# A change to a kernel

A Trainium2 kernel in Tile for eight cores. Each change is traced through the code before it is run; then its result is given, and at the end why.

## The inputs

From the reference program:

~~~python
D_MODEL = 1024
BATCH = 1
SEQ = 512
DEPTH = 2
EPS = 1e-6
N_BRANCH = 3
BRANCH_W = 1024
W_A = BRANCH_W
LRU_BLOCKS = 4
LRU_BLOCK = W_A // LRU_BLOCKS
CONV_W = 4
LRU_C = 8.0
W_B = BRANCH_W
RWKV_HEAD = 64
RWKV_HEADS = W_B // RWKV_HEAD
DECAY_LORA = 64
ICLR_LORA = 64
RWKV_GN_EPS = 64e-5
W_C = BRANCH_W
RET_HEADS = 4
RET_HEAD = W_C // RET_HEADS
RET_CHUNK = 128
ROPE_BASE = 10000.0
RET_GN_EPS = 1e-5
B_COLS = 4 * W_B + DECAY_LORA + ICLR_LORA
C_COLS = 4 * W_C
OFF_GA = W_A
OFF_B = 2 * W_A
OFF_C = OFF_B + B_COLS
OFF_M = OFF_C + C_COLS
N_IN = OFF_M + N_BRANCH * D_MODEL
kernel_name = "hybrid_rglru_rwkv7_retention_gated_merge"
_drawn_inputs = setup_float32
def setup_float32(seed: int = 0) -> dict:
    key = jax.random.key(0)
    ks = jax.random.split(key, 22)
    f32 = jnp.float32
    nrm = lambda k, shp: jax.random.normal(k, shp, f32)
    a_c = jax.random.uniform(ks[8], (DEPTH, W_A), f32, 0.9, 0.999)
    a_base = a_c ** (1.0 / LRU_C)
    return {
        "x": nrm(ks[0], (BATCH, SEQ, D_MODEL)),
        "norm_w": 1.0 + 0.02 * nrm(ks[1], (DEPTH, D_MODEL)),
        "w_in": nrm(ks[2], (DEPTH, D_MODEL, N_IN)) * D_MODEL ** -0.5,
        "b_merge": 0.02 * nrm(ks[3], (DEPTH, N_BRANCH * D_MODEL)),
        "conv_w": nrm(ks[4], (DEPTH, CONV_W, W_A)) * CONV_W ** -0.5,
        "conv_b": 0.02 * nrm(ks[5], (DEPTH, W_A)),
        "lru_gate_w": nrm(ks[6], (DEPTH, 2, LRU_BLOCKS, LRU_BLOCK, LRU_BLOCK)) * LRU_BLOCK ** -0.5,
        "lru_gate_b": 0.02 * nrm(ks[7], (DEPTH, 2, W_A)),
        "lru_lambda": jnp.log(a_base) - jnp.log1p(-a_base),
        "shift_mu": jax.random.uniform(ks[9], (DEPTH, B_COLS), f32),
        "decay_w0": jax.random.uniform(ks[10], (DEPTH, W_B), f32, -6.0, -1.0),
        "decay_w2": nrm(ks[11], (DEPTH, DECAY_LORA, W_B)) * 0.5 * DECAY_LORA ** -0.5,
        "iclr_a0": 0.1 * nrm(ks[12], (DEPTH, W_B)),
        "iclr_a2": nrm(ks[13], (DEPTH, ICLR_LORA, W_B)) * ICLR_LORA ** -0.5,
        "k_k": 0.85 + 0.05 * nrm(ks[14], (DEPTH, W_B)),
        "k_a": 1.0 + 0.05 * nrm(ks[15], (DEPTH, W_B)),
        "r_k": 0.1 * nrm(ks[16], (DEPTH, RWKV_HEADS, RWKV_HEAD)),
        "lnx_w": 1.0 + 0.02 * nrm(ks[17], (DEPTH, W_B)),
        "lnx_b": 0.02 * nrm(ks[18], (DEPTH, W_B)),
        "w_branch": nrm(ks[19], (DEPTH, N_BRANCH, BRANCH_W, D_MODEL)) * BRANCH_W ** -0.5,
        "w_out": nrm(ks[20], (DEPTH, D_MODEL, D_MODEL)) * D_MODEL ** -0.5,
        "final_norm_w": 1.0 + 0.02 * nrm(ks[21], (D_MODEL,)),
    }
def setup_float32(seed=0):
    import zlib
    import numpy as np
    out = dict(_drawn_inputs(seed))
    spreads = {}
    factors = {'b_merge': 8.0,
     'lru_gate_b': 41.992,
     'decay_w2': 6.686,
     'iclr_a0': 4.282,
     'k_k': 3.674,
     'k_a': 2.769,
     'lnx_w': 8.0,
     'lnx_b': 7.979,
     'final_norm_w': 7.553}
    for name, (base, spread) in spreads.items():
        noise = np.random.default_rng([zlib.crc32(name.encode()), seed]).standard_normal(out[name].shape)
        drawn = base * np.exp(spread * noise) if base else spread * noise
        out[name] = __import__('jax').numpy.asarray(drawn.astype(out[name].dtype))
    for name, factor in factors.items():
        out[name] = (out[name] * factor).astype(out[name].dtype)
    return out
def setup_inputs():
    return {k: jnp.asarray(v).astype(jnp.bfloat16) for k, v in setup_float32(0).items()}
~~~

## The kernel

This version passes the check below. Parts that the changes do not touch are left out, as marked.

~~~python
import math
import numpy as np
import ml_dtypes
import concourse.bass as bass
from concourse import mybir
BF = mybir.dt.bfloat16
F32 = mybir.dt.float32
I32 = mybir.dt.int32
A = mybir.ActivationFunctionType
O = mybir.AluOpType
ALL = ("core_a", "core_b", "hbm")
GROUPS = [list(range(8))]
D = 1024
L = 2
DB = {"hh", "S", "U0", "U1", "T0", "T1", "KR", "kh", "bb", "p_v", "p_r", "kp2", "EL", "em2", "PC", "p_k", "An", "tg", "thm0", "thm1", "thm2", "rkp", "sc", "kkn", "Vt", "tmB", "tmH", "Rr", "W1", "W2", "G", "Nn", "QT", "yb"}
NSEG = 2
T = 512 // NSEG
RT = T // 8
NT = T // 128
NU = 2 * NT
OFF_GA = 1024
OFF_B = 2048
OFF_C = OFF_B + 4224
OFF_M = OFF_C + 4096
DECAY_C = math.exp(-0.5)
MAGIC = 0x5F3759DF
# ... lines 27 to 51 left out
    def add(name, arr):
        nonlocal off
        cols[name] = (off, arr.shape[1])
        parts.append(arr.astype(np.float32))
        off += arr.shape[1]
# ... lines 57 to 83 left out
    def __init__(self):
        self.clk = dict(v=0.0, s=0.0, g=0.0, p=0.0, d=0.0)
        self.ready = {}
        self.fin = 0.0
        self.count = 0
    @staticmethod
    def key(ap):
        return ap.tensor.name
    def at(self, *aps):
        return max([0.0] + [self.ready.get(self.key(a), 0.0) for a in aps])
    def put(self, ap, t):
        self.ready[self.key(ap)] = t
        self.fin = max(self.fin, t)
    def engine(self, e, n):
        plan = self
# ... lines 99 to 124 left out
def kernel(tc, ins, outs):
# ... lines 126 to 133 left out
    plan = _Plan()
# ... lines 135 to 138 left out
    with es:
# ... lines 140 to 144 left out
        PB = {"f": 4, "rw": 4}
        def ptile(tag, shape=None, dt=F32):
            return ps_.tile(shape or [128, 512], dt, name=tag, tag=tag, bufs=PB[tag])
        def big(shape=None, dt=F32):
            return ptile("f", shape, dt)
        def sm(shape=None, dt=F32):
            return ptile("rw", shape, dt)
        def rt(shape=None, dt=F32):
            return ptile("f", shape, dt)
        def ro(shape=None, dt=F32):
            return ptile("f", shape, dt)
        def wk(name, shape=None, dt=BF, bufs=None):
            kw = {"bufs": bufs if bufs is not None else (2 if name in DB or name[:2] in ("sa", "xa") else 1)}
            return sp.tile(shape or [128, T], dt, name=name, tag=name, **kw)
        def dma(o, i, eng=None):
            if eng is None:
                plan.clk["d"] = max(plan.clk["d"], 2.0) + 1.46 * int(np.prod(o.shape)) / 131072
                plan.ready[plan.key(o)] = plan.clk["d"] + 2
            return (eng or nc.sync).dma_start(out=o, in_=i)
        xr = kp.tile([RT * NSEG, D], BF, name="xr", tag="xr")
        for sg in range(NSEG):
            dma(xr[sg * RT:(sg + 1) * RT, :], ins["x"][0, bass.ds(pid * RT + sg * T, RT), :])
        cst = kp.tile([128, cst_np.shape[1]], BF, name="cst")
        dma(cst[:, 0:514], cst_d[:, 0:514])
        def C(name):
            o, n = ccol[name]
            return cst[:, o:o + n]
        pnw = kp.tile([24, 128], BF, name="pnw")
        dma(pnw[0:16, :], ins["norm_w"][:, :].rearrange("l (k p) -> (l k) p", p=128), nc.scalar)
        dma(pnw[16:24, :], ins["final_norm_w"][:].rearrange("(k p) -> k p", p=128), nc.scalar)
        prm = kp.tile([128, 128], BF, name="prm")
# ... lines 176 to 178 left out
        pspec = []
        def addp(name, src, n=1, lay=True):
            nonlocal row
            if lay:
                for l in range(L):
                    pcol["%s%d" % (name, l)] = row + l * n
            else:
                pcol[name] = row
            tot = n * L if lay else n
            pspec.append((row, tot, src))
            row += tot
        own = bass.ds(pid * 128, 128)
        oth = bass.ds(mate * 128, 128)
        for nm, key in (("w0", "decay_w0"), ("a0", "iclr_a0"), ("kk", "k_k"), ("ka", "k_a")):
# ... lines 193 to 211 left out
        PD = []
# ... lines 213 to 215 left out
        W = []
        rmask = kp.tile([128, 512], BF, name="rmask")
        pend = []
        def hold(o, i_):
            pend.append((o, i_))
        def flush(n=None, dep=None):
            n = len(pend) if n is None else n
            for _ in range(min(n, len(pend))):
                o, i_ = pend.pop(0)
                if dep is not None:
                    plan.clk["d"] = max(plan.clk["d"], plan.clk["p"])
                d_ = dma(o, i_)
                if dep is not None:
                    tc.add_manual_dep(d_.ins, dep.ins.name, mybir.DependencyInfo(mybir.DependencyClass.Sync, mybir.DependencyReason.DATA), reason="pace loads")
        def early(l):
            d = {}
            wv = ins["w_in"][l].rearrange("(k p) n -> p k n", p=128)
            def ld(name, width, src, l=l):
                t = wp.tile([128, 8, width], BF, name="%s%d" % (name, l))
                hold(t[:], src)
                return t
            d["wl"] = ld("wl", 128, wv[:, :, OFF_B + 4096:OFF_B + 4224])
            for jn, nm in enumerate(["r", "k", "v", "g"]):
                pass
            d["k"] = ld("wk", 128, wv[:, :, bass.ds(OFF_B + 1024 + pid * 128, 128)])
            t = wp.tile([128, 128], BF, name="w2a2%d" % l)
            hold(t[0:64, :], ins["decay_w2"][l])
            hold(t[64:128, :], ins["iclr_a2"][l])
            d["w2a2"] = t
            if l == 0:
                hold(cst[:, 514:], cst_d[:, 514:])
            d["r"] = ld("wr", 128, wv[:, :, bass.ds(OFF_B + pid * 128, 128)])
            d["v"] = ld("wv", 128, wv[:, :, bass.ds(OFF_B + 2048 + pid * 128, 128)])
            d["g"] = ld("wg", 128, wv[:, :, bass.ds(OFF_B + 3072 + pid * 128, 128)])
            if l == 0:
                hold(rmask[:], ret_d[bass.ds(half, 1), :, :].rearrange("o p n -> p (o n)"))
            t = wp.tile([128, 2, 2, 128], BF, name="gw%d" % l)
            gsrc = ins["lru_gate_w"][l, :, 0]
            hold(t[:, 0], gsrc[:, bass.ds(par * 128, 128), :].rearrange("g p c -> p g c"))
            hold(t[:, 1], gsrc[:, bass.ds(128 - par * 128, 128), :].rearrange("g p c -> p g c"))
            d["gw"] = t
            W.append(d)
        def mid(l):
            d = W[l]
            wv = ins["w_in"][l].rearrange("(k p) n -> p k n", p=128)
            def ld2(name, width, src):
                t = wp.tile([128, 8, width], BF, name=name, tag=name)
                hold(t[:], src)
                return t
            d["rq"] = ld2("rq", 256, wv[:, :, bass.ds(OFF_C + half * 256, 256)])
            d["rk"] = ld2("rk", 256, wv[:, :, bass.ds(OFF_C + 1024 + half * 256, 256)])
            t = wp.tile([128, 8, 256], BF, name="rv", tag="rv")
            hold(t[:, :, 0:128], wv[:, :, bass.ds(OFF_C + 2048 + pid * 128, 128)])
            hold(t[:, :, 128:256], wv[:, :, bass.ds(OFF_C + 2048 + mate * 128, 128)])
            d["rv"] = t
            d["ga"] = ld2("ga", 128, wv[:, :, bass.ds(OFF_GA + pid * 128, 128)])
            d["xm"] = ld2("xm", 128, wv[:, :, bass.ds(mate * 128, 128)])
            d["xo"] = ld2("xo", 128, wv[:, :, bass.ds(pid * 128, 128)])
            d["rg"] = ld2("rg", 128, wv[:, :, bass.ds(OFF_C + 3072 + pid * 128, 128)])
        def late(l):
            d = W[l]
            wv = ins["w_in"][l].rearrange("(k p) n -> p k n", p=128)
            d["pm"] = []
            for n in range(3):
                t = wp.tile([128, 8, 128], BF, name="pm%d" % n, tag="pm%d" % n)
                hold(t[:], wv[:, :, bass.ds(OFF_M + n * 1024 + pid * 128, 128)])
                d["pm"].append(t)
            t = wp.tile([128, 24, 128], BF, name="wb", tag="wb")
            hold(t[:], ins["w_branch"][l].rearrange("n (k p) c -> p (n k) c", p=128))
            d["wb"] = t
            t = wp.tile([128, 8, 1024], BF, name="wo", tag="wo")
            hold(t[:], ins["w_out"][l].rearrange("(k p) c -> p k c", p=128))
            d["wo"] = t
        early(0)
        mid(0)
        late(0)
        flush(4)
        NR = RT * NSEG
        xT = kp.tile([128, 8, NR], F32, name="xT")
        for hb in range(2):
            pt = ro([128, 4, NR], BF)
            for k in range(4):
# ... lines 298 to 301 left out
        PN = kp.tile([128, 24], F32, name="PN")
        v.tensor_copy(PN[:], pt[:])
        def bc(ap, shape):
            return ap.to_broadcast(shape)
        def rsqrt(x, n, scale, add, mx, name, out_dt=BF, rep=0):
            xx = wk(name + "x", [128, n], F32)
            if mx is not None:
                v.tensor_scalar(xx[:], x, scale, mx, O.mult, O.max)
            else:
                v.tensor_scalar(xx[:], x, scale, add, O.mult, O.add)
            y = wk(name + "y", [128, n], F32)
            t_ = wk(name + "t", [128, n], F32)
            v.tensor_scalar(t_[:].bitcast(I32), xx[:].bitcast(I32), 1, None, O.arith_shift_right)
            v.tensor_scalar(y[:].bitcast(I32), t_[:].bitcast(I32), -1.0, float(MAGIC), O.mult, O.add)
            o = wk(name + "o", [128, n] if not rep else [128, n, rep], out_dt)
            f = 1.0
            for it in range(2):
                v.tensor_tensor(t_[:], y[:], y[:], O.mult)
                v.scalar_tensor_tensor(t_[:], t_[:], f * f, xx[:], O.mult, O.mult)
                if it == 0:
                    v.scalar_tensor_tensor(y[:], t_[:], 3.0, y[:], O.subtract, O.mult)
                    f = f * -0.5
                else:
                    v.tensor_scalar(t_[:], t_[:], 3.0, f * -0.5, O.subtract, O.mult)
                    if rep:
                        v.tensor_tensor(o[:], t_[:].unsqueeze(2).to_broadcast([128, n, rep]), y[:].unsqueeze(2).to_broadcast([128, n, rep]), O.mult)
                    else:
                        v.tensor_tensor(o[:], t_[:], y[:], O.mult)
            return o
        def allgather(dst, src, pat):
            cc, recv = opened[0], opened[1].pop(0)
            inc = cc.remote_dma_broadcast_einops(dst, src, remote_sem=recv, **pat)
            cc.wait_inc(recv, inc, acquire=[dst])
            plan.put(dst, plan.at(src) + (2.0 if "rearrange" in pat else 3.4))
        opened = [None, []]
        def opencc(outs_):
            @contextmanager
            def f():
                with tc.collective(replica_groups=GROUPS, shared_outs=outs_, sems=len(outs_)) as cc:
                    opened[0], opened[1] = cc, list(cc.sems)
                    yield
            return f()
        def norm_rows(sg):
            xs = xT[:, :, sg * RT:(sg + 1) * RT]
            sq = wk("rsq", [128, 8, RT])
            v.tensor_tensor(sq[:], xs, xs, O.mult)
            yield [sq]
            pp = ro([128, RT])
            for k in range(8):
                pe.matmul(pp[:], lhsT=C("ones"), rhs=sq[:, k, :], start=(k == 0), stop=(k == 7))
            rs = rsqrt(pp[:], RT, 1.0 / D, 1e-6, None, "rn", F32)
            tmp = wk("rtmp", [128, 8, RT], F32)
            v.tensor_tensor(tmp[:], xs, bc(rs[:].unsqueeze(1), [128, 8, RT]), O.mult)
            return tmp
        last = [None]
        def new_h():
            return gp.tile([128, 8, 8, RT], BF, name="hT", tag="hT", bufs=3)
        def send_h(l, sg, hT):
            tmp = yield from norm_rows(sg)
            hm = gp.tile([128, 8, RT], BF, name="hm", tag="hm")
            c0 = 8 * l
            last[0] = v.tensor_tensor(hm[:], tmp[:], bc(PN[:, c0:c0 + 8].unsqueeze(2), [128, 8, RT]), O.mult)
            allgather(hT[:], hm[:], dict(repeat="R p k t -> S p k R t"))
            return hT
        carry = [dict() for _ in range(L)]
        flags, H, owner, YT = {}, {}, [None], {}
        def stage(l, sg):
            hT = H[l, sg]
            bx = {}
            fl = flags[l, sg] = set()
            fp = flags.get((l, sg - 1))
            seq = l * NSEG + sg - 1
            fq = flags.get((seq // NSEG, seq % NSEG))
            def turn(name):
                while fq is not None and name not in fq:
                    yield None
            def after(*names):
                while fp is not None and not set(names) <= fp:
                    yield None
            def sends():
                while owner[0] != (l, sg):
                    yield None
            w = W[l]
            if l == 0 and sg == NSEG - 1:
                early(1)
            cy = carry[l]
            first = sg == 0
            t0 = sg * T
            def proj(wt, lo=0, al=None):
                p = (al or big)([128, T])
                for k in range(8):
                    mm = pe.matmul(p[:], lhsT=wt[:, k, lo:lo + 128], rhs=hT[:, k, :, :].rearrange("p r t -> p (r t)"), start=(k == 0), stop=(k == 7))
                if l == 0 and sg == NSEG - 1:
                    flush(1, mm)
                return p
            def shift(name, p, mu, omu):
                a = wk("sa", [128, T + 1], F32, bufs=3)
                hal = kp.tile([128, 1], F32, name="hal_%s%d" % (name, l)) if first else cy["hal" + name]
                cy["hal" + name] = hal
                if first:
                    v.memset(a[:, 0:1], 0.0)
                else:
                    v.tensor_copy(a[:, 0:1], hal[:])
                s.activation(a[:, 1:T + 1], p[:], A.Copy, scale=mu)
                o = wk("p_" + name)
                v.scalar_tensor_tensor(o[:], p[:], omu, a[:, 0:T], O.mult, O.add)
                if sg < NSEG - 1:
                    v.tensor_copy(hal[:], a[:, T:T + 1])
                return o
            def psh(nm, key, j):
                return shift(nm, proj(w[key], 0, sm if nm != "g" else big), pc("mu", l, j), px("omu", l, j))
            def spread(rn_, heads, al=sm):
                pb = al([128, T])
                for tt in range(NT):
                    if heads == 2:
                        lh = rn_[:, tt * 2:tt * 2 + 2, :].rearrange("p h c -> p (h c)")
                    else:
                        lh = bc(rn_[:, tt:tt + 1], [128, 128])
                    pe.matmul(pb[:, tt * 128:(tt + 1) * 128], lhsT=lh, rhs=C("ident"), start=True, stop=True)
                return pb
            def th_r():
                yield from turn("front")
                yield [w["wl"], hT]
                wla = shift("wl", proj(w["wl"], 0, sm), pc("muL", l), px("omuL", l))
                yield [w["k"], hT]
                kx = psh("k", "k", 1)
                tw = wk("tw", [64, T])
                s.activation(tw[:], wla[0:64, :], A.Tanh)
                yield [tw]
                z = sm([128, T])
                pe.matmul(z[:], lhsT=w["w2a2"][0:64, :], rhs=tw[:], start=True, stop=True)
                za = sm([128, T])
                pe.matmul(za[:], lhsT=w["w2a2"][64:128, :], rhs=wla[64:128, :], start=True, stop=True)
                thd = wk("thd", None, F32)
                s.activation(thd[:], z[:], A.Tanh, scale=0.5, bias=px("hw0", l))
                thA = wk("thA")
                s.activation(thA[:], za[:], A.Tanh, scale=0.5, bias=px("ha0", l))
                ldc = wk("ldc", None, F32)
                v.tensor_scalar(ldc[:], thd[:], -0.5 * DECAY_C, -0.5 * DECAY_C, O.mult, O.add)
                Lc = wk("Lc", None, F32)
                v.tensor_tensor_scan(Lc[:], C("rst"), ldc[:], 0.0, O.mult, O.add)
                EL = wk("EL", [128, NT, 130], BF)
# ... lines 444 to 448 left out
                PC = wk("PC", [128, NT], F32)
                s.activation(PC[:], Lc3[:, :, 127], A.Exp)
                ksq = wk("ksq")
                s.activation(ksq[:], kx[:], A.Square, scale=pc("kk", l))
                yield [ksq]
                pss = sm([128, NU])
                for tt in range(NT):
                    pe.matmul(pss[:, tt * 2:tt * 2 + 2], lhsT=ksq[:, tt * 128:(tt + 1) * 128], rhs=C("sel"), start=True, stop=True)
                rn = rsqrt(pss[:], NU, 1.0, None, 1e-24, "kn", rep=64)
                yield [rn]
                nb = spread(rn, 2)
                kkn = wk("kkn")
                v.scalar_tensor_tensor(kkn[:], kx[:], pc("kk", l), nb[:], O.mult, O.mult)
                KR = wk("KR", [128, NT, 2, 128])
                yield [w["r"], hT]
                rx = psh("r", "r", 0)
                r3 = lambda ap: ap.rearrange("p (n t) -> p n t", n=NT)
                v.tensor_tensor(KR[:, :, 0, :], r3(kkn[:]), EL[:, :, 1:129], O.mult)
                v.tensor_tensor(KR[:, :, 1, :], r3(rx[:]), EL[:, :, 2:130], O.mult)
                kka = wk("kka")
                v.scalar_tensor_tensor(kka[:], thA[:], 1.0, kkn[:], O.add, O.mult)
                bb = wk("bb")
                v.tensor_tensor(bb[:], kka[:], em2[:], O.mult)
                kf = wk("kf")
                v.tensor_scalar(kf[:], thA[:], pc("ka", l), px("ka2", l), O.mult, O.add)
                kp2 = wk("kp2")
                v.tensor_tensor(kp2[:], kx[:], kf[:], O.mult)
                kh = wk("kh")
                v.tensor_tensor(kh[:], kp2[:], em2[:], O.mult)
                yield [w["v"], hT]
                vx = psh("v", "v", 2)
                fl.add("front")
                yield None
                sc = wk("sc", [128, NU, 4, 128])
                An = wk("An", [128, NU, 128])
                for h in range(2):
                    hs = slice(64 * h, 64 * h + 64)
                    for tt in range(NT):
                        u = h * NT + tt
                        ts_ = slice(tt * 128, tt * 128 + 128)
                        yield None
                        pq = sm([128, 4, 128])
                        pe.matmul(pq[:, 0:2, :], lhsT=bb[hs, ts_], rhs=KR[hs, tt, :, :], start=True, stop=True)
                        pe.matmul(pq[:, 2:4, :], lhsT=kh[hs, ts_], rhs=KR[hs, tt, :, :], start=True, stop=True)
                        v.tensor_tensor(sc[:, u], pq[:], C("smask").rearrange("p (a b) -> p a b", a=4), O.mult)
                    yield None
                    pa = sm([128, NT, 128])
                    for tt in range(NT):
                        ts_ = slice(tt * 128, tt * 128 + 128)
                        pe.matmul(pa[:, tt, :], lhsT=KR[hs, tt, 0, :], rhs=bb[hs, ts_], start=True, stop=True)
                    v.tensor_tensor(An[:, h * NT:(h + 1) * NT, :], pa[:], bc(C("amask").unsqueeze(1), [128, NT, 128]), O.mult)
                tmB = wk("tmB", [128, NT, 128])
                tmH = wk("tmH", [128, NT, 128])
                Rr = wk("Rr", [128, 2, NT, 128])
                yield None
                ptr = sm([128, 3, NT, 128], BF)
                for tt in range(NT):
                    ts_ = slice(tt * 128, tt * 128 + 128)
                    pe.transpose(ptr[:, 0, tt, :], bb[:, ts_], C("ident"))
                    pe.transpose(ptr[:, 1, tt, :], kh[:, ts_], C("ident"))
                    pe.transpose(ptr[:, 2, tt, :], KR[:, tt, 0, :], C("ident"))
                s.copy(tmB[:], ptr[:, 0])
                s.copy(tmH[:], ptr[:, 1])
                for h in range(2):
                    s.copy(Rr[:, h, :, 0:64], ptr[:, 2, :, 64 * h:64 * h + 64])
                yield None
                pv = sm([128, NT, 128])
                for tt in range(NT):
                    pe.matmul(pv[:, tt, :], lhsT=vx[:, tt * 128:tt * 128 + 128], rhs=C("center"), start=True, stop=True)
# ... lines 518 to 526 left out
                U = wk("U0", shp)
# ... lines 528 to 536 left out
                    def odd(ap):
                        return ap.rearrange("p (b two c) -> p b two c", two=2, c=sz)[:, :, 1, :]
                    def even(ap):
                        return ap.rearrange("p (b two c) -> p b two c", two=2, c=sz)[:, :, 0, :]
                    def cols(tile_, par_):
                        return tile_[:].rearrange("p u (b two c) -> p (u b) two c", two=2, c=sz)[:, :, par_, :]
# ... lines 543 to 584 left out
                G = wk("G", [128, NT, 128])
# ... lines 586 to 594 left out
                QT = wk("QT")
                v.tensor_tensor(QT[:], pqt[:], KR[:, :, 1, :].rearrange("p n t -> p n t"), O.add) if False else v.tensor_tensor(r3(QT[:]), r3(pqt[:]), KR[:, :, 1, :], O.add)
                yb = wk("yb")
                for tt in range(NT):
# ... lines 599 to 602 left out
                    S = cy.get("S")
# ... lines 604 to 610 left out
                    if not (sg == NSEG - 1 and tt == NT - 1):
# ... lines 612 to 614 left out
                        else:
                            pst = sm([128, 128])
                            pe.matmul(pst[:], lhsT=G[:, tt, :], rhs=S[:], start=True, stop=True)
                            v.scalar_tensor_tensor(Sn[:], pst[:], PC[:, tt:tt + 1], Nn[:, tt, :], O.mult, O.add)
                        cy["S"] = Sn
# ... lines 620 to 623 left out
                yield [ysq]
                pvs = sm([128, NU])
                for tt in range(NT):
                    pe.matmul(pvs[:, tt * 2:tt * 2 + 2], lhsT=ysq[:, tt * 128:(tt + 1) * 128], rhs=C("sel"), start=True, stop=True)
                rv = rsqrt(pvs[:], NU, 1.0 / 64, 64e-5, None, "yv", rep=64)
                yield [rv]
                yn = wk("yn")
                v.tensor_tensor(yn[:], yb[:], spread(rv, 2)[:], O.mult)
                v.tensor_scalar(yn[:], yn[:], px("hlw", l), px("hlb", l), O.mult, O.add)
                rkp = wk("rkp")
                v.tensor_tensor(rkp[:], rx[:], kp2[:], O.mult)
                yield [rkp]
                pbn = sm([128, T])
                pe.matmul(pbn[:], lhsT=RKM[l][:], rhs=rkp[:], start=True, stop=True)
                bon = wk("bon")
                v.tensor_tensor(bon[:], pbn[:], vx[:], O.mult)
                v.tensor_tensor(yn[:], yn[:], bon[:], O.add)
                while "tg" not in bx:
                    yield None
                tg = bx["tg"]
                ysb = gp.tile([128, T], BF, name="ysb", tag="ysb")
                v.tensor_tensor(ysb[:], yn[:], tg[:], O.mult)
                yield from sends()
                allgather(YT["B"][:], ysb[:], dict(repeat="R p t -> S p R t"))
                fl.add("YB")
            def th_g():
                yield from turn("g")
                yield [w["g"], hT]
                yield from after("g")
                gx = psh("g", "g", 3)
                tg = wk("tg")
                s.activation(tg[:], gx[:], A.Tanh, scale=0.5)
                v.scalar_tensor_tensor(tg[:], tg[:], 1.0, gx[:], O.add, O.mult)
                bx["tg"] = tg
                fl.add("g")
                yield None
            def th_c():
                yield from turn("C")
                def rot(key, name, dst):
                    xb = wk("xrot", [128, 2, T])
                    for e in range(2):
                        yield [w[key], hT]
                        s.copy(xb[:, e, :], proj(w[key], 128 * e)[:])
                    mc = wk("mcr", [128, 2, T])
                    ms = wk("msr", [128, 2, T])
                    cs = C("cos")[:, t0:t0 + T].unsqueeze(1).to_broadcast([128, 2, T])
                    sn = C("sin")[:, t0:t0 + T].unsqueeze(1).to_broadcast([128, 2, T])
                    v.tensor_tensor(mc[:], xb[:], cs, O.mult)
                    v.tensor_tensor(ms[:], xb[:], sn, O.mult)
                    v.tensor_tensor(dst[:, 0, :], mc[:, 0, :], ms[:, 1, :], O.subtract)
                    v.tensor_tensor(dst[:, 1, :], mc[:, 1, :], ms[:, 0, :], O.add)
                qT = wk("qT", [128, 2, T])
                yield from rot("rq", "q", qT)
                kT = wk("kTr%d" % sg, [128, 2, T])
                yield from rot("rk", "k", kT)
                rvt = wk("rvt%d" % sg, [128, NT, 256])
                for tt in range(NT):
                    yield [w["rv"], hT]
                    pv = big([128, 256])
                    for k in range(8):
                        nr = 128 // RT
                        pe.matmul(pv[:], lhsT=hT[:, k, tt * nr:(tt + 1) * nr, :].rearrange("p r t -> p (r t)"), rhs=w["rv"][:, k, :], start=(k == 0), stop=(k == 7))
                    mean = wk("rmean", [128, 1], F32)
                    vf = wk("rvf", [128, 256])
                    s.activation(vf[:], pv[:], A.Copy, accum_out=mean[:])
                    v.tensor_scalar(mean[:], mean[:], 1.0 / 256, None, O.mult)
                    v.tensor_scalar(rvt[:, tt, :], vf[:], mean[:], None, O.subtract)
                cy["kT%d" % sg], cy["rvt%d" % sg] = kT, rvt
                if l == 0 and sg == NSEG - 1:
                    mid(1)
                yield from after("kv")
                fl.add("kv")
                njt = (t0 + T) // 128
# ... lines 697 to 710 left out
                for e in range(2):
# ... lines 712 to 716 left out
                    if e == 0:
                        s.copy(ob[:], po[:])
                    s.activation(osq[:, e], po[:], A.Square)
                yield [osq]
                pvs = rt([128, NT])
                for tt in range(NT):
                    for e in range(2):
                        pe.matmul(pvs[:, tt:tt + 1], lhsT=osq[:, e, tt * 128:(tt + 1) * 128], rhs=C("ones")[:, 0:1], start=(e == 0), stop=(e == 1))
                rv = rsqrt(pvs[:], NT, 1.0 / 256, 1e-5, None, "ov")
                yield [rv]
                v.tensor_tensor(ob[:], ob[:], spread(rv, 1, rt)[:], O.mult)
                yield [w["rg"], hT]
                pg_ = proj(w["rg"])
                tg = wk("tgc")
                s.activation(tg[:], pg_[:], A.Tanh, scale=0.5)
                v.scalar_tensor_tensor(tg[:], tg[:], 1.0, pg_[:], O.add, O.mult)
                ysc = gp.tile([128, T], BF, name="ysc", tag="ysc")
                v.scalar_tensor_tensor(ysc[:], ob[:], 0.5, tg[:], O.mult, O.mult)
                fl.add("C")
                yield from sends()
                allgather(YT["C"][:], ysc[:], dict(repeat="R p t -> S p R t"))
                fl.add("YC")
            def th_a():
                yield from turn("A")
                cv = []
                for key, cw, cb in (("xo", "cwo", "cbo"), ("xm", "cwm", "cbm")):
                    yield [w[key], hT]
                    yield from after("cv" + key)
                    xa = wk("xa" + key, [128, T + 4])
                    if first:
                        v.memset(xa[:, 0:4], 0.0)
                    else:
                        s.copy(xa[:, 0:4], cy["xa" + key][:, T:T + 4])
                    s.copy(xa[:, 4:T + 4], proj(w[key])[:])
                    cy["xa" + key] = xa
                    fl.add("cv" + key)
                    acc = wk("cacc" + key, None, F32)
                    s.activation(acc[:], xa[:, 1:T + 1], A.Identity, scale=pc(cw, l, 0), bias=pc(cb, l))
                    for jx in (1, 2):
                        v.scalar_tensor_tensor(acc[:], xa[:, 1 + jx:T + 1 + jx], pc(cw, l, jx), acc[:], O.mult, O.add)
                    o = wk("conv" + key)
                    v.scalar_tensor_tensor(o[:], xa[:, 4:T + 4], pc(cw, l, 3), acc[:], O.mult, O.add)
                    cv.append(o)
                th = []
                for gi in range(2):
                    yield [w["gw"]] + cv
                    p = rt([128, T])
                    for e in range(2):
                        pe.matmul(p[:], lhsT=w["gw"][:, e, gi, :], rhs=cv[e][:], start=(e == 0), stop=(e == 1))
                    t_ = wk("th%d" % gi, None, F32)
                    s.activation(t_[:], p[:], A.Tanh, scale=0.5, bias=px("hgb", l, gi))
                    th.append(t_)
                av = wk("av", None, F32)
                s.activation(av[:], th[0][:], A.Exp, scale=px("c2", l), bias=px("c2", l))
                tu = wk("tu", None, F32)
                s.activation(tu[:], th[0][:], A.Tanh, scale=px("nc2", l), bias=px("nc2", l))
                m2 = wk("m2", None, F32)
                v.tensor_tensor(m2[:], av[:], av[:], O.mult)
                v.scalar_tensor_tensor(m2[:], m2[:], 1.0, tu[:], O.add, O.mult)
                s.activation(m2[:], m2[:], A.Sqrt)
                if first:
                    v.memset(m2[:, 0:1], 1.0)
                bi = wk("bi", None, F32)
                v.scalar_tensor_tensor(bi[:], th[1][:], 1.0, cv[0][:], O.add, O.mult)
                v.scalar_tensor_tensor(bi[:], bi[:], 0.25, m2[:], O.mult, O.mult)
                yield from after("hh")
                hh = wk("hh", None, F32)
                v.tensor_tensor_scan(hh[:], av[:], bi[:], 0.0 if first else cy["hh"][:, T - 1:T], O.mult, O.add)
                cy["hh"] = hh
                fl.add("hh")
                yield [w["ga"], hT]
                pg_ = proj(w["ga"])
                tg = wk("tga")
                s.activation(tg[:], pg_[:], A.Tanh, scale=0.5)
                v.scalar_tensor_tensor(tg[:], tg[:], 1.0, pg_[:], O.add, O.mult)
                ysa = gp.tile([128, T], BF, name="ysa", tag="ysa")
                v.tensor_tensor(ysa[:], hh[:], tg[:], O.mult)
                fl.add("A")
                yield from sends()
                allgather(YT["A"][:], ysa[:], dict(repeat="R p t -> S p R t"))
                fl.add("YA")
            def th_m():
                yield from turn("M")
                thm = bx["thm"] = []
                for n in range(3):
                    yield [w["pm"][n], hT]
                    p = proj(w["pm"][n])
                    t_ = wk("thm%d" % n)
                    s.activation(t_[:], p[:], A.Tanh, scale=0.5, bias=px("hbm", l, n))
                    thm.append(t_)
                fl.add("M")
                yield None
            def th_t():
                while owner[0] != (l, sg):
                    yield None
                mg = []
                for n in (2, 0, 1):
                    Y = YT["ABC"[n]]
                    while "Y" + "ABC"[n] not in fl or "M" not in fl:
                        yield None
                    thm = bx["thm"]
                    yield [Y, w["wb"], thm[n]]
                    p = ro([128, T])
                    for k in range(8):
                        pe.matmul(p[:], lhsT=w["wb"][:, n * 8 + k, :], rhs=Y[:, k, :], start=(k == 0), stop=(k == 7))
                    m_ = wk("mg%d" % n)
                    v.scalar_tensor_tensor(m_[:], thm[n][:], 1.0, p[:], O.add, O.mult)
                    mg.append(m_)
                v.tensor_tensor(mg[0][:], mg[0][:], mg[1][:], O.add)
                ms_ = gp.tile([128, T], BF, name="mgs", tag="mgs")
                v.tensor_tensor(ms_[:], mg[0][:], mg[2][:], O.add)
                MT = YT["MT"]
                allgather(MT[:], ms_[:], dict(rearrange="R p (S t) -> S p R t"))
                yield [MT, w["wo"]]
                pr = ro([128, 8, RT])
                for m in range(8):
                    for k in range(8):
                        pe.matmul(pr[:, m, :], lhsT=w["wo"][:, k, m * 128:(m + 1) * 128], rhs=MT[:, k, :], start=(k == 0), stop=(k == 7))
                xs = xT[:, :, sg * RT:(sg + 1) * RT]
                v.scalar_tensor_tensor(xs, pr[:], 0.5, xs, O.mult, O.add)
                if l == 0 and sg == NSEG - 1:
                    late(1)
                    flush()
                if l + 1 < L:
                    H[l + 1, sg] = YT["next"]
                    yield from send_h(l + 1, sg, YT["next"])
                else:
                    FO = YT["next"]
                    yield from finish(sg, FO)
                    dma(out[0, sg * T:(sg + 1) * T, :], FO[:].rearrange("r p f -> (r p) f"))
            return dict(t=th_t(), r=th_r(), c=th_c(), a=th_a(), g=th_g(), m=th_m())
        def finish(sg, FO):
            tmp = yield from norm_rows(sg)
            c0 = 16
            fm = wk("fm", [128, 8, RT])
            v.tensor_tensor(fm[:], tmp[:], bc(PN[:, c0:c0 + 8].unsqueeze(2), [128, 8, RT]), O.mult)
            yield [fm]
            po = ro([RT, 8, 128], BF)
            for k in range(8):
                pe.transpose(po[:, k, :], fm[:, k, :], C("ident"))
            fo = kp.tile([RT, D], BF, name="xr_fo", tag="xr")
            s.copy(fo[:], po[:].rearrange("p k c -> p (k c)"))
            allgather(FO[:], fo[:], dict(repeat="R p f -> S R p f"))
# ... lines 860 to 868 left out
        P = kp.tile([128, 128], F32, name="P")
        v.tensor_copy(P[:], pt[:])
        PX = kp.tile([128, L, 24], F32, name="PX")
        def pc(name, l, j=0):
            c = pcol["%s%d" % (name, l)] + j
            return P[:, c:c + 1]
        xcol = {"omu": 0, "omuL": 4, "hw0": 5, "ha0": 6, "ka2": 7, "hlw": 8, "hlb": 9, "c2": 10, "nc2": 11, "hgb": 12, "hbm": 14, "t0": 17, "t1": 18}
        def px(name, l, j=0, n=1):
            c = xcol[name] + j
            return PX[:, l, c:c + n]
        RKM = []
        for l in range(L):
            c0 = pcol["mu%d" % l]
            v.tensor_scalar(px("omu", l, 0, 4), P[:, c0:c0 + 4], -1.0, 1.0, O.mult, O.add)
            v.tensor_scalar(px("omuL", l), pc("muL", l), -1.0, 1.0, O.mult, O.add)
# ... lines 884 to 899 left out
            t = kp.tile([128, 128], BF, name="rkm%d" % l)
# ... lines 901 to 903 left out
        for m in range(1, 7):
            Xz[m] = kp.tile([128, NU, 128], BF, name="xz%d" % m)
            g.memset(Xz[m][:], 0.0)
        cbias = kp.tile([128, 2], F32, name="cbias")
        v.memset(cbias[:, 0:1], -math.log(2.0))
        import concourse.tile as _t
        print("FREE", _t.free_sbuf_bytes_per_partition(tc))
        order = [(l, sg) for l in range(L) for sg in range(NSEG)]
        prio = {k_: i for i, k_ in enumerate("trcagm")}
        live = {}
        started = set()
        nstage = 0
        blk = None
        with tc.manual_schedule(engines={mybir.EngineType.PE}):
            while True:
                for i, key in enumerate(order):
                    if key in started or key not in H:
                        continue
                    if i >= 2 and any(k_[0] == order[i - 2] for k_ in live):
                        continue
                    started.add(key)
                    t_in = plan.at(H[key][:])
                    for nm, gen_ in stage(*key).items():
                        live[key, nm] = [gen_, t_in]
                if owner[0] is None and nstage < len(order) and order[nstage] in started:
                    l, sg = order[nstage]
                    YT.clear()
                    for n_ in "CAB":
                        YT[n_] = gp.tile([128, 8, T], BF, name="Y" + n_, tag="Y" + n_, bufs=1)
                    YT["MT"] = gp.tile([128, 8, RT], BF, name="MT", tag="MT")
                    YT["next"] = new_h() if l + 1 < L else nc.dram_tensor("FO%d" % sg, [8, RT, D], BF)
                    blk = opencc([x_[:] for x_ in YT.values()])
                    blk.__enter__()
                    owner[0] = (l, sg)
                if not live:
                    break
                now = plan.clk["p"]
                def rank(it):
                    (key, nm), (gen_, t_) = it
                    late_ = max(0.0, t_ - now)
                    return (late_ if late_ > 0.1 else 0.0, 0 if nm == "t" else 1, order.index(key), prio[nm])
                moved = False
                for (key, nm), rec in sorted(live.items(), key=rank):
                    n0 = plan.count
                    plan.fin = 0.0
                    try:
                        need = next(rec[0])
                    except StopIteration:
                        del live[key, nm]
                        if nm == "t":
                            blk.__exit__(None, None, None)
                            owner[0] = None
                            nstage += 1
                        moved = True
                        break
                    if need is not None:
                        rec[1] = plan.at(*[x_[:] for x_ in need])
                        moved = True
                        break
                    if plan.count != n0:
                        rec[1] = max(rec[1], plan.fin)
                        moved = True
                        break
                assert moved, [k_ for k_ in live]
~~~

## The check

Each version is built for the chip and then run in the instruction-level simulator with its race detector on. The run must end, and the outputs must be finite and agree with the reference within bounds. A version can fail by a data race, a semaphore race, a deadlock, NaN or inf, wrong values, a read of memory that it has not written, or a refusal by the build. The simulator fills memory that was never written with NaN and refuses most reads of bytes that still belong to an earlier tile. Tile gives a tile its slot at its first write; tiles of one tag take their slots in the order in which the code first writes them, while other ready work may be reordered; a deadlock over slots is found when the kernel is built.

## Change 1, to the kernel above

~~~diff
--- before.py
+++ after.py
@@ -272,7 +272,7 @@
             d["xm"] = ld2("xm", 128, wv[:, :, bass.ds(mate * 128, 128)])
             d["xo"] = ld2("xo", 128, wv[:, :, bass.ds(pid * 128, 128)])
             d["rg"] = ld2("rg", 128, wv[:, :, bass.ds(OFF_C + 3072 + pid * 128, 128)])
-        def late(l):
+        def gates(l):
             d = W[l]
             wv = ins["w_in"][l].rearrange("(k p) n -> p k n", p=128)
             d["pm"] = []
@@ -280,6 +280,9 @@
                 t = wp.tile([128, 8, 128], BF, name="pm%d" % n, tag="pm%d" % n)
                 hold(t[:], wv[:, :, bass.ds(OFF_M + n * 1024 + pid * 128, 128)])
                 d["pm"].append(t)
+        def late(l):
+            d = W[l]
+            wv = ins["w_in"][l].rearrange("(k p) n -> p k n", p=128)
             t = wp.tile([128, 24, 128], BF, name="wb", tag="wb")
             hold(t[:], ins["w_branch"][l].rearrange("n (k p) c -> p (n k) c", p=128))
             d["wb"] = t
@@ -288,6 +291,7 @@
             d["wo"] = t
         early(0)
         mid(0)
+        gates(0)
         late(0)
         flush(4)
         NR = RT * NSEG
@@ -364,6 +368,8 @@
             allgather(hT[:], hm[:], dict(repeat="R p k t -> S p k R t"))
             return hT
         carry = [dict() for _ in range(L)]
+        busy = {}
+        pmm = [None]
         flags, H, owner, YT = {}, {}, [None], {}
         def stage(l, sg):
             hT = H[l, sg]
@@ -387,11 +393,24 @@
             cy = carry[l]
             first = sg == 0
             t0 = sg * T
+            def ensure(wt):
+                while any(plan.key(o_) == plan.key(wt[:]) for o_, _ in pend):
+                    flush(1, pmm[0])
             def proj(wt, lo=0, al=None):
+                ensure(wt)
+                lk = "r" if al is sm else "f"
+                yield [wt, hT]
+                while busy.get(lk):
+                    yield None
+                busy[lk] = True
                 p = (al or big)([128, T])
                 for k in range(8):
+                    if k in (3, 6):
+                        yield []
                     mm = pe.matmul(p[:], lhsT=wt[:, k, lo:lo + 128], rhs=hT[:, k, :, :].rearrange("p r t -> p (r t)"), start=(k == 0), stop=(k == 7))
-                if l == 0 and sg == NSEG - 1:
+                busy[lk] = False
+                pmm[0] = mm
+                if (l, sg) != (0, 0):
                     flush(1, mm)
                 return p
             def shift(name, p, mu, omu):
@@ -409,7 +428,7 @@
                     v.tensor_copy(hal[:], a[:, T:T + 1])
                 return o
             def psh(nm, key, j):
-                return shift(nm, proj(w[key], 0, sm if nm != "g" else big), pc("mu", l, j), px("omu", l, j))
+                return shift(nm, (yield from proj(w[key], 0, sm if nm != "g" else None)), pc("mu", l, j), px("omu", l, j))
             def spread(rn_, heads, al=sm):
                 pb = al([128, T])
                 for tt in range(NT):
@@ -422,11 +441,12 @@
             def th_r():
                 yield from turn("front")
                 yield [w["wl"], hT]
-                wla = shift("wl", proj(w["wl"], 0, sm), pc("muL", l), px("omuL", l))
+                wla = shift("wl", (yield from proj(w["wl"], 0, sm)), pc("muL", l), px("omuL", l))
                 yield [w["k"], hT]
-                kx = psh("k", "k", 1)
+                kx = yield from psh("k", "k", 1)
                 tw = wk("tw", [64, T])
                 s.activation(tw[:], wla[0:64, :], A.Tanh)
+                ensure(w["w2a2"])
                 yield [tw]
                 z = sm([128, T])
                 pe.matmul(z[:], lhsT=w["w2a2"][0:64, :], rhs=tw[:], start=True, stop=True)
@@ -461,7 +481,7 @@
                 v.scalar_tensor_tensor(kkn[:], kx[:], pc("kk", l), nb[:], O.mult, O.mult)
                 KR = wk("KR", [128, NT, 2, 128])
                 yield [w["r"], hT]
-                rx = psh("r", "r", 0)
+                rx = yield from psh("r", "r", 0)
                 r3 = lambda ap: ap.rearrange("p (n t) -> p n t", n=NT)
                 v.tensor_tensor(KR[:, :, 0, :], r3(kkn[:]), EL[:, :, 1:129], O.mult)
                 v.tensor_tensor(KR[:, :, 1, :], r3(rx[:]), EL[:, :, 2:130], O.mult)
@@ -476,7 +496,7 @@
                 kh = wk("kh")
                 v.tensor_tensor(kh[:], kp2[:], em2[:], O.mult)
                 yield [w["v"], hT]
-                vx = psh("v", "v", 2)
+                vx = yield from psh("v", "v", 2)
                 fl.add("front")
                 yield None
                 sc = wk("sc", [128, NU, 4, 128])
@@ -650,7 +670,7 @@
                 yield from turn("g")
                 yield [w["g"], hT]
                 yield from after("g")
-                gx = psh("g", "g", 3)
+                gx = yield from psh("g", "g", 3)
                 tg = wk("tg")
                 s.activation(tg[:], gx[:], A.Tanh, scale=0.5)
                 v.scalar_tensor_tensor(tg[:], tg[:], 1.0, gx[:], O.add, O.mult)
@@ -663,7 +683,7 @@
                     xb = wk("xrot", [128, 2, T])
                     for e in range(2):
                         yield [w[key], hT]
-                        s.copy(xb[:, e, :], proj(w[key], 128 * e)[:])
+                        s.copy(xb[:, e, :], (yield from proj(w[key], 128 * e))[:])
                     mc = wk("mcr", [128, 2, T])
                     ms = wk("msr", [128, 2, T])
                     cs = C("cos")[:, t0:t0 + T].unsqueeze(1).to_broadcast([128, 2, T])
@@ -678,11 +698,18 @@
                 yield from rot("rk", "k", kT)
                 rvt = wk("rvt%d" % sg, [128, NT, 256])
                 for tt in range(NT):
+                    ensure(w["rv"])
                     yield [w["rv"], hT]
+                    while busy.get("f"):
+                        yield None
+                    busy["f"] = True
                     pv = big([128, 256])
                     for k in range(8):
+                        if k in (3, 6):
+                            yield []
                         nr = 128 // RT
                         pe.matmul(pv[:], lhsT=hT[:, k, tt * nr:(tt + 1) * nr, :].rearrange("p r t -> p (r t)"), rhs=w["rv"][:, k, :], start=(k == 0), stop=(k == 7))
+                    busy["f"] = False
                     mean = wk("rmean", [128, 1], F32)
                     vf = wk("rvf", [128, 256])
                     s.activation(vf[:], pv[:], A.Copy, accum_out=mean[:])
@@ -726,7 +753,7 @@
                 yield [rv]
                 v.tensor_tensor(ob[:], ob[:], spread(rv, 1, rt)[:], O.mult)
                 yield [w["rg"], hT]
-                pg_ = proj(w["rg"])
+                pg_ = yield from proj(w["rg"])
                 tg = wk("tgc")
                 s.activation(tg[:], pg_[:], A.Tanh, scale=0.5)
                 v.scalar_tensor_tensor(tg[:], tg[:], 1.0, pg_[:], O.add, O.mult)
@@ -738,6 +765,8 @@
                 fl.add("YC")
             def th_a():
                 yield from turn("A")
+                while "rg" not in w:
+                    yield None
                 cv = []
                 for key, cw, cb in (("xo", "cwo", "cbo"), ("xm", "cwm", "cbm")):
                     yield [w[key], hT]
@@ -747,7 +776,7 @@
                         v.memset(xa[:, 0:4], 0.0)
                     else:
                         s.copy(xa[:, 0:4], cy["xa" + key][:, T:T + 4])
-                    s.copy(xa[:, 4:T + 4], proj(w[key])[:])
+                    s.copy(xa[:, 4:T + 4], (yield from proj(w[key]))[:])
                     cy["xa" + key] = xa
                     fl.add("cv" + key)
                     acc = wk("cacc" + key, None, F32)
@@ -759,6 +788,7 @@
                     cv.append(o)
                 th = []
                 for gi in range(2):
+                    ensure(w["gw"])
                     yield [w["gw"]] + cv
                     p = rt([128, T])
                     for e in range(2):
@@ -785,7 +815,7 @@
                 cy["hh"] = hh
                 fl.add("hh")
                 yield [w["ga"], hT]
-                pg_ = proj(w["ga"])
+                pg_ = yield from proj(w["ga"])
                 tg = wk("tga")
                 s.activation(tg[:], pg_[:], A.Tanh, scale=0.5)
                 v.scalar_tensor_tensor(tg[:], tg[:], 1.0, pg_[:], O.add, O.mult)
@@ -797,18 +827,24 @@
                 fl.add("YA")
             def th_m():
                 yield from turn("M")
+                while "pm" not in w:
+                    yield None
                 thm = bx["thm"] = []
                 for n in range(3):
                     yield [w["pm"][n], hT]
-                    p = proj(w["pm"][n])
+                    p = yield from proj(w["pm"][n])
                     t_ = wk("thm%d" % n)
                     s.activation(t_[:], p[:], A.Tanh, scale=0.5, bias=px("hbm", l, n))
                     thm.append(t_)
+                if l == 0 and sg == NSEG - 1:
+                    gates(1)
                 fl.add("M")
                 yield None
             def th_t():
                 while owner[0] != (l, sg):
                     yield None
+                ensure(w["wb"])
+                ensure(w["wo"])
                 mg = []
                 for n in (2, 0, 1):
                     Y = YT["ABC"[n]]
@@ -941,7 +977,7 @@
                 def rank(it):
                     (key, nm), (gen_, t_) = it
                     late_ = max(0.0, t_ - now)
-                    return (late_ if late_ > 0.1 else 0.0, 0 if nm == "t" else 1, order.index(key), prio[nm])
+                    return (late_ if late_ > (0.35 if nm in "tr" else 0.1) else 0.0, 0 if nm == "t" else 1, order.index(key), prio[nm])
                 moved = False
                 for (key, nm), rec in sorted(live.items(), key=rank):
                     n0 = plan.count
~~~

### Trace

1. Hunks in order.
- `late` splits into `gates` (tags pm0..pm2) and `late` (wb, wo); `gates(0)` precedes `late(0)`.
- `busy` and `pmm` are new Python state.
- `ensure` pops `pend` until a weight's DMA is issued. `proj` becomes a generator with pauses at k=3 and k=6 (PSUM tags f and rw), and it flushes in every stage but (0,0).
- `psh` and its callers take `yield from`; `ensure` is added for w2a2, gw, rv, wb and wo.
- The rv loop gets the same pauses and `busy["f"]`.
- `th_a` waits for "rg" in `w`, and `th_m` waits for "pm" and calls `gates(1)`.
- `rank` has a 0.35 threshold for t and r.

2. Generator conversion: does any caller still treat `proj` as a tile? The callers are wl, `psh` (k, r, v, g), `rot` (rq, rk), rg, xo/xm, ga and pm, and each has `yield from`. `psh` holds a `yield from`, so it is a generator, and all four of its uses are `yield from psh(...)`. `rot` was one already. Part of th_c is left out; the diff shows no changed call there, so nothing is guessed.

3. Paused accumulation: does an instruction placed in the gap disturb the open sum? The trip is k=0,1,2 (start at k=0), pause, 3,4,5, pause, 6,7 (stop at 7). The Trainium skill says a `first_mm` clears written bits over its own 2 KiB bank and the quadrants written, and no other bank. `PB = {"f": 4, "rw": 4}` gives eight banks, each PSUM tile padded to one. p is 128 × 256 × 4 = 1 KiB per partition, so it owns a whole bank, and a gap matmul or bf16 transpose writes a different live tile. The evacuation is traced after k=7, so no reader enters early. Closed by the one-tile-per-bank allocation.

4. PSUM slots: can the gap exhaust a tag? `busy[lk]` admits one open group per tag, so an open p holds one slot of four and three remain. Visible gap users of f (`ro` in `th_t` and in `norm_rows` and `finish`, which it calls, `rt` in `th_a`, `pvs` in `th_c`, `spread` with `rt`) write a tile and trace its reader before yielding. Their release needs only ScalarE or VectorE work on finished matmuls, never the paused k=3..7. In rw, visible segments of `th_r` hold at most two tiles at once, z and za. Slots come from a free pool, so a tile needs any free bank, not the oldest. The triangular solve is partly left out, so its peak cannot be counted; the visible lines show no cycle.

5. Python scheduler: can `busy` starve? The holder pauses with `yield []`; `plan.at()` is then 0.0, `need is not None`, so `moved = True`. A waiter does `yield None` with an unchanged count and the loop goes on to the next record. The holder waits on nothing else and always resumes, then clears the flag. The rv loop does the same. Closed by `busy[lk] = False` and `busy["f"] = False`.

6. `al` mapping: `psh` passes `None` for g, giving `(al or big)` in tag f with lk "f"; `sm` gives rw with lk "r". Consistent.

7. Weights: is any read traced before its DMA? `proj` begins with `ensure(wt)`. The non-proj reads are w2a2, gw, rv, wb and wo, each with its own `ensure`. Two-part tiles (w2a2, gw, rv) have two entries of one tensor, and the `while any(...)` pops both. `pmm[0]` may be None, which `flush` accepts. For layer 1, `early(1)` runs when stage (0,1) is created, before (1,0) exists.

8. Dictionary keys: does (1,0) read a missing one? `th_c` passes `turn("C")` only after (0,1) sets "C", later than `mid(1)`. `th_a` could pass `turn("A")` sooner, and `while "rg" not in w` covers it, rg being the last key of `mid`. `gates(1)` precedes `fl.add("M")`. `th_t` of (1,0) waits for ownership, which passes on after (0,1) ran `late(1)` and `flush()`.

9. Slot reuse of weights: `mid(1)` is called while (0,1) may still have to read ga, xm, xo and rg of layer 0. Can an early flush of xm1 overwrite xm0? The first write of xm1 takes its slot only after the release of xm0, which depends on all of xm0's accessors, including matmuls traced later. The stage-(0,1) reads need no layer 1 load. pm1 is held after all three pm0 projections of (0,1), and wb1/wo1 after the wo0 matmuls.

10. Does that wait close a cycle? The suspicious order is (1,0) reading rg1 on PE before (0,1) reads xm0, with rg1's DMA queued behind xm1's. Stage (1,0) starts only once every thread of (0,0) has ended, and its `th_c` must then issue rq, rk, rv and attention first. `rank` prefers (0,1) whenever it is not late, and `th_a` of (0,1) waits only on turn A, which (0,0) has granted by then. Other ready loads may also be scheduled past one that lacks its slot. Possible on paper, but not shown on this order.

11. Key names: `plan.key` is the tensor name, and tiles of both layers may be named "xo". If names coincide, `ensure(w["xo"])` in (0,1) pops layer 1's load early. That only issues loads sooner, still guarded by step 9. The manual dependency points from a DMA to an already traced matmul, so it goes backwards in trace order and, slot waits (step 10) apart, adds no cycle.

12. Half-written SBUF tiles: `xa[:, 0:4]` is now written before the pauses and `xa[:, 4:T + 4]` after. Tag "xa"+key has two buffers, the previous xa is the other one, and `turn("A")` serializes stages. `cy["xa" + key] = xa` is set after the full write. xrot is filled for e=0 and e=1 before `mc` reads it, with one `th_c` front at a time. Shift halos are touched after `proj` returns, under turn front or turn g.

13. `rank`: the 0.35 threshold changes only trace order. Front tags with one buffer remain ordered by turns, and stage i+2 cannot start before stage i ends. `nm in "tr"` matches the single-letter names as intended.

14. Weighing: no fault follows from the printed lines. The riskiest new access is the paused matmul group in a bank beside other threads' groups, closed by one bank per tile and one open group per tag. The residual risk is a slot or load-order deadlock (steps 4 and 10). The forecast is that the version should pass.

Verdict before the run: it passes the check (chance of passing: 80 in 100).

### Result

The version passed the check.

## Why change 1 passed

A near version read memory that it had not written, or went out of bounds:

~~~text
concourse.bass_interp.WorkerFailure: Worker process crashed during simulation: 1 (exit code 1), 2 (exit code 1), 3 (exit code 1), 4 (exit code 1), 5 (exit code 1), 6 (exit code 1), 7 (exit code 1), 8 (exit code 1)
Worker 1 raised RuntimeError: Attempt to read data for sbuf tensor pm0_1454 (id: 259) accessed memory that's potentially conflicting with
- pm0_158 (line 280, id: 25)
(The other workers' errors are in this exception's `raised`, and on stderr.)
~~~

From that version to this one:

~~~diff
--- before.py
+++ after.py
@@ -370,4 +370,5 @@
         carry = [dict() for _ in range(L)]
         busy = {}
+        pmm = [None]
         flags, H, owner, YT = {}, {}, [None], {}
         def stage(l, sg):
@@ -393,5 +394,9 @@
             first = sg == 0
             t0 = sg * T
+            def ensure(wt):
+                while any(plan.key(o_) == plan.key(wt[:]) for o_, _ in pend):
+                    flush(1, pmm[0])
             def proj(wt, lo=0, al=None):
+                ensure(wt)
                 lk = "r" if al is sm else "f"
                 yield [wt, hT]
@@ -405,5 +410,6 @@
                     mm = pe.matmul(p[:], lhsT=wt[:, k, lo:lo + 128], rhs=hT[:, k, :, :].rearrange("p r t -> p (r t)"), start=(k == 0), stop=(k == 7))
                 busy[lk] = False
-                if l == 0 and sg == NSEG - 1:
+                pmm[0] = mm
+                if (l, sg) != (0, 0):
                     flush(1, mm)
                 return p
@@ -441,4 +447,5 @@
                 tw = wk("tw", [64, T])
                 s.activation(tw[:], wla[0:64, :], A.Tanh)
+                ensure(w["w2a2"])
                 yield [tw]
                 z = sm([128, T])
@@ -692,4 +699,5 @@
                 rvt = wk("rvt%d" % sg, [128, NT, 256])
                 for tt in range(NT):
+                    ensure(w["rv"])
                     yield [w["rv"], hT]
                     while busy.get("f"):
@@ -781,4 +789,5 @@
                 th = []
                 for gi in range(2):
+                    ensure(w["gw"])
                     yield [w["gw"]] + cv
                     p = rt([128, T])
@@ -835,4 +844,6 @@
                 while owner[0] != (l, sg):
                     yield None
+                ensure(w["wb"])
+                ensure(w["wo"])
                 mg = []
                 for n in (2, 0, 1):
~~~

The easiest break was a projection traced before its weight's DMA. `gates(1)` creates the layer 1 `pm` tiles but `hold` only appends their copies to `pend`. Stage (1,0) can then pass `while "pm" not in w`, since the tile object exists although nothing has written it.

In the near version `proj` had no `ensure(wt)`, and it flushed only `if l == 0 and sg == NSEG - 1`. A (1,0) projection therefore issued no load. The full `flush()` sits in `th_t` of (0,1), after the output projection, and `th_m` of (1,0) can run before it.

The message fits: a read of `pm0_1454` hit memory still tied to `pm0_158`. Only `gates` makes tiles of tag pm0, once per layer, so these are the layer 1 and layer 0 tiles. The message names no instruction, but a layer 1 `pm` tile is read only in `proj` by `th_m`, and first by that of (1,0).

In this version `proj` begins with `ensure(wt)`, which flushes `pend` until no entry bears that tile's name. The DMA is thus traced before the matmul, takes the slot after the old tile's accessors, and the matmul waits for it. `pmm` only paces those loads, and the wider `flush(1, mm)` only traces them earlier, each with a Sync dependency on the projection's matmul. The deciding rule comes from the code and the message: a tile's write must be traced before its read.

On a chip. No chip run of this version is shown, and a pass in the simulator leaves that open.

The trace in hindsight. Step 7 decided it: "`proj` begins with `ensure(wt)`".
Step 10 has one false phrase: "waits only on turn A". Before the xm read, `th_a` also meets `while "rg" not in w`, `after("cv" + key)` and `busy`; with (0,0) ended and layer 0 loaded, all are satisfied or released.
Step 7 skipped `cst[:, 514:]` and `rmask`, which also sit in `pend`. The kernel before the change passed without `ensure`, and the printed lines issue only `flush(4)` before (0,0) reads wr, so left-out lines must flush wr and, first-in first-out, the late `cst` columns ahead of it. Where `rmask` is issued and where both are first read rests on left-out lines.
Step 11's doubt is likely settled: `pm0_158` and `pm0_1454` show names made unique. The pass settles the slot deadlock doubts of steps 4 and 10 for this build; step 4 rested partly on left-out lines.

To carry over. When loads are queued in a Python list and thread order is loosened, check for every reader that its tile's DMA is traced first; a dictionary key proves only that the tile object exists.
